# A change to a kernel

A Trainium2 kernel in raw Bass. Each change is traced through the code before it is run; then its result is given, and at the end why.

## The inputs

From the reference program:

~~~python
D_MODEL = 1024
BATCH = 1
SEQ = 256
DEPTH = 2
HEAD_DIM = 64
MOBA_HEADS = 4
DIFF_HEADS = 4
DSA_HEADS = 4
DIFF_V_DIM = 2 * HEAD_DIM
IDX_HEADS = 8
IDX_DIM = 64
MOBA_BLOCK = 256
MOBA_TOPK = 3
DSA_TOPK_MAX = 256
ROPE_THETA = 10000.0
EPS = 1e-6
Q_BLOCK = 128
MOBA_Q_CHUNK = 32
D_FF = -(-8 * D_MODEL // (3 * 256)) * 256
MOBA_W = MOBA_HEADS * HEAD_DIM
DIFF_QK_W = DIFF_HEADS * 2 * HEAD_DIM
DIFF_V_W = DIFF_HEADS * DIFF_V_DIM
DSA_W = DSA_HEADS * HEAD_DIM
IDX_Q_W = IDX_HEADS * IDX_DIM
MIX_W = MOBA_W + DIFF_V_W + DSA_W
IN_COLS = 3 * MOBA_W + 2 * DIFF_QK_W + DIFF_V_W + 3 * DSA_W + IDX_Q_W + IDX_DIM + IDX_HEADS
DEPTH_2 = 1
NEG_INF = -1e30
FORCE_SCORE = 1e4
N_BRANCH = 3
GMLP_WIDTH = 1024
GMLP_GROUPS = 4
GMLP_GROUP_DIM = GMLP_WIDTH // GMLP_GROUPS
GMLP_CHUNK = 128
NSA_HEADS = 16
NSA_KV_GROUPS = 4
NSA_HEAD_DIM = 64
NSA_HPG = NSA_HEADS // NSA_KV_GROUPS
NSA_Q_WIDTH = NSA_HEADS * NSA_HEAD_DIM
NSA_KV_WIDTH = NSA_KV_GROUPS * NSA_HEAD_DIM
CMP_BLOCK = 32
def setup_inputs(seed=0):
    out = dict(first_inputs(seed))
    for name, value in second_inputs(seed + 1).items():
        if name != "x":
            out[name + "_2"] = value
    return out
def setup_inputs(seed=0):
    import zlib
    import numpy as np
    out = dict(_drawn_inputs(seed))
    spreads = {}
    factors = {'gmlp_ln_g_2': 5.362,
     'gmlp_ln_b_2': 5.463,
     'nsa_pe_k_2': 64.0,
     'nsa_pe_v_2': 4.14,
     'rnn_ba_2': 8.0,
     'rnn_bx_2': 3.636,
     'gmlp_bs_2': 3.2,
     'nsa_wk1_2': 3.962,
     'nsa_wk2_2': 3.897}
    for name, (base, spread) in spreads.items():
        noise = np.random.default_rng([zlib.crc32(name.encode()), seed]).standard_normal(out[name].shape)
        drawn = base * np.exp(spread * noise) if base else spread * noise
        out[name] = __import__('jax').numpy.asarray(drawn.astype(out[name].dtype))
    for name, factor in factors.items():
        out[name] = (out[name] * factor).astype(out[name].dtype)
    return out
~~~

## The kernel

This version passes the check below. Parts that the changes do not touch are left out, as marked.

~~~python
from contextlib import ExitStack
import math
import numpy as np
import concourse.bass as bass
from concourse import mybir
F32 = mybir.dt.float32
F32R = mybir.dt.float32r
ALU = mybir.AluOpType
ACT = mybir.ActivationFunctionType
AX = mybir.AxisListType
P = 128
SEQ = 256
RT = SEQ // P
D = 1024
KT = D // P
LAYERS = 2
# ... lines 17 to 20 left out
DFF = 2816
COLS = 512
UNIT = COLS
SLOT = 4 * UNIT
RING = 3
TOPK = 64
IDX_HEADS = 8
FF_STEP = 256
FF_STEPS = DFF // FF_STEP
IQ, DQ, DK, MQ, MK, SQ, SK, IK, IW, VALUES = 0, 512, 1024, 1536, 1792, 2048, 2304, 2560, 2624, 2632
PRODUCTS = ((IQ, 512), (IK, 368), (MQ, 512), (DQ, 512), (DK, 512), (SQ, 512), (IK + 368, 364), (IK + 732, 364))
# ... lines 32 to 48 left out
V_CUTS = {4: (0, 308), 8: (308, 666), 9: (666, 1024)}
CMP = 15
KV_GROUPS = 4
# ... lines 52 to 62 left out
        self.sem, self.n = sem, 0
# ... lines 64 to 70 left out
def block_one_and_two(nc, t):
    ctx = ExitStack()
    with ctx:
        def sb(name, shape, dt=F32):
            return ctx.enter_context(nc.sbuf_tensor(name, shape, dt))
        def sem(name):
            return ctx.enter_context(nc.semaphore(name))
        raw = [sb(f"raw{j}", [P, SLOT]) for j in range(RING)]
# ... lines 79 to 85 stand in the diff
        z = sb("z", [P, RT, Z_COLS])
        headsT = sb("headsT", [P, 21, SEQ])
        probs = sb("probs", [P, 3, COLS])
        probsT = sb("probsT", [P, 3, COLS])
        scr = sb("scr", [P, 2, COLS])
        sqr = sb("sqr", [P, COLS])
        gain = sb("gain", [P, D])
        ident = sb("ident", [P, P])
        causal = sb("causal", [P, 3 * P])
        index = sb("index", [P, 3 * P])
        chosen = index
        rope_c = sb("rope_c", [P, RT, HD])
# ... lines 98 to 105 left out
        flat = [m[:, :, :].rearrange("p k c -> p (k c)")[:, 0:COMP_K * COMP]
                .rearrange("p (j m) -> p j m", m=COMP) for m in mixT]
        flat_f = mix[:, :, :].rearrange("p r c -> p (r c)")[:, 0:COMP_K * COMP]
# ... lines 109 to 114 left out
            par[:, a:b] for a, b in ((0, 4), (4, 36), (36, 44), (44, 52), (52, 60), (60, 68)))
        cmask = index[:, 0:2 * CMP].rearrange("p (r n) -> p r n", r=2)
        any_ok = index[:, 32:33]
        cstat = index[:, 64:96]
# ... lines 119 to 124 stand in the diff
        bn = rope_c[:, :, :].rearrange("p r d -> p (r d)")
        sp = rope_s[:, :, :].rearrange("p r d -> p (r d)")
        lam = sb("lam", [P, 4])
        eps = sb("eps", [P, 1])
        ssq = sb("ssq", [P, 16])
        rs_q = sb("rs_q", [P, RT])
        rs_half = sb("rs_half", [P, RT])
        nmax = sb("nmax", [P, 8])
        sums = sb("sums", [P, 2, 8])
        inv = sb("inv", [P, 8])
        hss = sb("hss", [P, 2, RT, 8])
        hln = sb("hln", [P, RT, 8])
# ... lines 137 to 141 left out
        bank = [ctx.enter_context(nc.psum_tensor(f"bank{i}", [P, COLS], F32)) for i in range(8)]
        raw_loaded = [sem(f"raw_loaded{j}") for j in range(RING)]
        hi_ready = sem("hi_ready")
        lo_ready = sem("lo_ready")
        pool_lo = sem("pool_lo")
        used = sem("used")
# ... lines 148 to 163 left out
        rs_ready = sem("rs_ready")
# ... lines 165 to 170 left out
        turned_lo = sem("turned_lo")
# ... lines 172 to 190 left out
        lam_exp = sem("lam_exp")
        drs = sem("drs")
        blended = sem("blended")
        gu_ready = sem("gu_ready")
# ... lines 195 to 200 stand in the diff
        down_added = sem("down_added")
        out_sem = sem("out_sem")
        free = [sem(f"free{r}") for r in range(2)]
        filled = sem("filled")
# ... lines 205 to 263 left out
        def gate_channels(b, r):
            t = 8 + 4 * (b - 18) + 2 * r
            return headsT[:, t:t + 2, :].rearrange("p a c -> p (a c)")
        def gate_buffer(b):
            return probs if b == 25 else scr
        def merged(r, n):
            return z[:, r, U2 + n * COLS:U2 + (n + 1) * COLS]
        def scr_ik(r):
            return sqr[:, r * P:(r + 1) * P]
        def turned_sets(l, s, b):
            return l * 6 + s if b == 0 else l * 5 + (0, None, 1, 2, 3, 4)[s]
        def free_at(t, i):
# ... lines 276 to 281 stand in the diff
            if b not in V_CUTS:
                return COLS
            lo, hi = V_CUTS[b]
            return hi - lo + (GATES if b == 4 else 0)
# ... lines 286 to 288 left out
        def _(eng):
            def load(t0, i, src):
                n, j = src.shape[1], i % RING
                eng.wait_ge(lo_ready, free_at(t0, i))
# ... lines 293 to 300 left out
            first = t["w1_groups"][0, 0]
# ... lines 302 to 304 left out
            eng.dma_start(raw[0][:, 0:2 * UNIT], first[0, :, 0:2 * UNIT]).then_inc(raw_loaded[0], 16)
            eng.dma_start(x[:, 1, 0:COLS], t["x"][P:2 * P, 0:COLS]).then_inc(x_loaded[0], 16)
            eng.dma_start(raw[1][:, 0:2 * UNIT], first[0, :, 2 * UNIT:4 * UNIT]).then_inc(raw_loaded[1], 16)
            load_x(1)
            eng.dma_start(raw[2][:, 0:2 * UNIT], first[1, :, 0:2 * UNIT]).then_inc(opening_loaded, 16)
            eng.dma_start(raw[2][:, 2 * UNIT:4 * UNIT], first[1, :, 2 * UNIT:4 * UNIT]).then_inc(raw_loaded[2], 16)
# ... lines 311 to 318 left out
            def next_gain(i, src):
                eng.wait_ge(gain_free, i)
                eng.dma_start(gain[:, :], src.partition_broadcast(P)).then_inc(gain_loaded, 16)
# ... lines 322 to 351 left out
            for dst, name in ((small[:, 0:416], "small2"), (par, "channel2")):
                eng.dma_start(dst, t[name]).then_inc(small_loaded, 16)
# ... lines 354 to 378 left out
        def _(eng):
# ... lines 380 to 386 left out
            for c in (0, 2):
                part = causal[:, c * P:(c + 1) * P]
# ... lines 389 to 393 left out
            for l in range(LAYERS):
# ... lines 395 to 438 left out
                for s, (c0, p, gains) in enumerate(zip(HEAD_SETS, HEAD_PRODUCTS, HEAD_GAINS)):
                    eng.wait_ge(prep, l * 5 + 1 + s)
                    for r in range(RT):
                        projected(p, r)
                        src = z[:, r, c0:c0 + COLS].rearrange("p (n d) -> p n d", d=HD)
                        rotate(src, [gain_c[:, r, g, :] for g in gains], [gain_s[:, r, g, :] for g in gains], 8,
                               scale=(l * 4 + s + 1, hrs[:, s % 2, r, :].unsqueeze(2).to_broadcast([P, 8, HD])),
                               last=(r == 1))
# ... lines 447 to 483 left out
        def _(eng):
            def three(out, a, a_cols, j, w, start, stop, first=True, n=COLS):
                wh, wl = whi[j][:, w:w + n], wlo[j][:, w:w + n]
                hi, lo = (s[:, a, a_cols] for s in three.act)
# ... lines 488 to 490 left out
            def chunk(t0, i, k0, nk=4, n=COLS, bank_read=None, between=None, among=None):
                first, last, j = k0 == 0, k0 + nk == KT, i % RING
# ... lines 493 to 515 left out
            def turn_half(i, h, src=mix):
                for r in range(RT):
                    turn_part(i, h, r, src)
# ... lines 519 to 527 left out
            def first_unit(t0, i, r, rows):
                hi, lo = three.act
                wh, wl = whi[0], wlo[0]
# ... lines 531 to 634 left out
            def blend_values(A, c0):
# ... lines 636 to 638 left out
                for r in range(RT):
                    for n in range(2):
                        v = c0 + n * P
                        for kt in range(r + 1):
                            b = 2 * (r + kt) + n
                            mm = eng.matmul(bank[5][:, (2 * r + n) * P:(2 * r + n + 1) * P],
                                            lhsT=probsT[:, b // 4, b % 4 * P:(b % 4 + 1) * P],
                                            rhs=z[:, kt, v:v + P], start=(kt == 0), stop=(kt == r))
                mm.then_inc(pv_ready, 1)
            def attend_values(A, v, dv):
# ... lines 649 to 651 left out
                for r in range(RT):
                    for h in range(4):
                        out = bank[5][:, (4 * r + h) * dv:(4 * r + h + 1) * dv]
                        for kt in range(r + 1):
                            mm = eng.matmul(out, lhsT=probsT[:, r + kt, h * P:(h + 1) * P], rhs=v(kt, h),
# ... lines 657 to 667 stand in the diff
                                turn_row_part(norm, 1, 0)
                                turn_row_part(norm, 1, 1)
# ... lines 670 to 712 stand in the diff
                                           (2 * kk + n) * UNIT, start=(first and kk == 0), stop=False)
                    mm.then_inc(used, 1)
                    three.act = hT
                def last_down(c, i):
                    eng.wait_ge(ff_lo, l * 2 * FF_STEPS + 2 * c + 2)
                    eng.wait_ge(lo_ready, done_at(t0 + c, i))
                    three.act = mixT
                    tiles = [(0, 0), (0, 1), (1, 0), (1, 1)] if following is not None else \
                        [(0, 0), (1, 0), (0, 1), (1, 1)]
                    for q, (n, r) in enumerate(tiles):
                        for kk in range(2):
                            mm = three(bank[2 + 2 * n + r][:, :], kk, slice(r * P, (r + 1) * P), i % RING,
                                       (2 * kk + n) * UNIT, start=False, stop=(kk == 1))
                        mm.then_inc(used if q == 3 else down_ready, 1)
# ... lines 727 to 752 stand in the diff
            eng.wait_ge(row_loaded, 16)
            for h in range(2):
                eng.matmul(bank[4 + h][:, :], lhsT=sqr[0:1, 0:P], rhs=scr[0:1, h, :], start=True, stop=True)\
                   .then_inc(gain_spread, 1)
            turn_half(0, 0)
            for l in range(LAYERS):
                t0, A = l * (CHUNKS1 // RING), l * NGRP
                def row_product(p, j, r, k0=0, k1=4):
                    i, n = 2 * p + 1 + j, PRODUCTS[p][1]
                    three.act = hT
                    if r == 0 and k0 == 0:
                        eng.wait_ge(lo_ready, done_at(t0, i))
# ... lines 765 to 771 left out
                    if r:
                        mm.then_inc(used, 1)
                    elif j:
                        mm.then_inc(half_ready, 1)
                def out_product(n, j, r):
                    i = 17 + 2 * j + n
                    three.act = mixT
                    if r == 0:
                        eng.wait_ge(lo_ready, done_at(t0, i))
                    eng.wait_ge(turned_lo, l * 12 + 4 + 2 * j + r + 1)
# ... lines 782 to 789 left out
                    if r:
                        mm.then_inc(used, 1)
# ... lines 792 to 858 left out
            def product_chunk(b, j, between=None, among=None):
                bank_read = lambda r: eng.wait_ge(free[r], product(b) - (b == 8))
# ... lines 861 to 1086 left out
        def _(eng):
            def split_hi(t0, i, n=SLOT):
                j = i % RING
                eng.wait_ge(raw_loaded[j], 16 * (t0 + i // RING) + 16)
                eng.wait_ge(used, free_at(t0, i))
                eng.activation(whi[j][:, 0:n], raw[j][:, 0:n], ACT.Copy).then_inc(hi_ready, 1)
            def norm_stats():
# ... lines 1094 to 1098 left out
                eng.activation(ssq[:, 4:6], ssq[:, 2:4], ACT.Exp, scale=-0.5).then_inc(rs_ready, 1)
            def turned_hi_copy(i, dst, scale=1.0, halves=(0, 1), rows=(0, 1)):
                for h in halves:
                    for r in rows:
                        eng.wait_ge(turned, i * 4 + 2 * h + r + 1)
                        eng.activation(dst[0][:, 4 * h:4 * h + 4, r * P:(r + 1) * P],
                                       bank[6 + r][:, :].rearrange("p (k c) -> p k c", k=4),
                                       ACT.Copy, scale=scale).then_inc(turned_hi, 1)
            def copy_z(l, p, r):
# ... lines 1108 to 1110 left out
                else:
                    eng.wait_ge(used, done_at(l * (CHUNKS1 // RING), 2 * p + 2))
# ... lines 1113 to 1117 left out
            def square_heads(l, s, r):
# ... lines 1119 to 1122 left out
                eng.activation(scr[:, r, :], z[:, r, c0:c0 + COLS], ACT.Square).then_inc(squares, 1)
# ... lines 1124 to 1130 left out
            def heads_copy(l, s, b):
# ... lines 1132 to 1134 left out
                eng.activation(headsT[:, t0:t0 + m, :], bank[6 + b][:, 0:m * SEQ].rearrange("p (m c) -> p m c", m=m),
                               ACT.Copy).then_inc(heads_copied[b], 1)
# ... lines 1137 to 1142 left out
            def attend_exp(A, par, tiles=(0, 1, 2), in_bank=True):
                eng.wait_ge(o_done, A + 1)
                for u in tiles:
# ... lines 1146 to 1148 left out
                    for h in heads:
                        c = h if u == 0 else 4 + 2 * h + u - 1
                        part = probs[:, u, h * keys:(h + 1) * keys]
# ... lines 1152 to 1158 left out
            def attend_copy(A, *tiles):
                for n, u in enumerate(tiles or (1, 0)):
                    eng.wait_ge(pT_ready, 3 * A + (u if tiles else 2 * n) + 1)
                    eng.wait_ge(pv_ready, A + 1)
                    eng.activation(probsT[:, u, :], bank[2 + u][:, :], ACT.Copy).then_inc(pT_act, 1)
            def blend_copy(A):
                eng.wait_ge(pT_ready, 3 * A + 2)
                eng.wait_ge(pv_ready, A + 1)
                eng.activation(probsT[:, 0, :], bank[2][:, :], ACT.Copy).then_inc(pT_act, 2)
            def diff_stats(l, i):
                W = 2 * HD
                eng.wait_ge(pv_ready, l * NGRP + i + 2)
                for c in range(4):
                    act(eng.activation(sqr[:, c * W:(c + 1) * W], bank[5][:, c * W:(c + 1) * W], ACT.Square,
                                       scale=inv[:, 2 * c:2 * c + 1], accum_out=dstat[:, c:c + 1]))
                act.wait(eng)
                act(eng.activation(ssq[:, 6:10], dstat[:, 0:4], ACT.Ln, bias=eps[:, 0:1], scale=1.0 / W))
# ... lines 1176 to 1215 stand in the diff
                eng.preload_act_table_set(LN_EXP)
            def opening_split():
                first, second = slice(0, 2 * UNIT), slice(2 * UNIT, 4 * UNIT)
                eng.wait_ge(opening_loaded, 16)
                eng.wait_ge(used, free_at(0, 2))
                eng.activation(whi[2][:, first], raw[2][:, first], ACT.Copy).then_inc(opening_hi, 1)
                eng.wait_ge(raw_loaded[2], 16)
                eng.activation(whi[2][:, second], raw[2][:, second], ACT.Copy).then_inc(hi_ready, 1)
            eng.preload_act_table_set(LN_EXP)
            eng.sem_inc(pT_act, 2)
            split_hi(0, 0, 2 * UNIT)
# ... lines 1227 to 1234 left out
            for l in range(LAYERS):
                t0, A = l * (CHUNKS1 // RING), l * NGRP
                hi = lambda p, j: split_hi(t0, 2 * p + 1 + j, 4 * PRODUCTS[p][1])
                if l:
                    split_hi(t0, 2)
                    eng.wait_ge(down_added, 4 * l)
# ... lines 1241 to 1244 left out
                eng.wait_ge(rs_ready, 2 * l + 1)
# ... lines 1246 to 1271 left out
            def whole(b, r):
                if r == 0:
                    eng.wait_ge(half_ready, half_of(b))
                else:
                    eng.wait_ge(used, done_at(T2, chunk2(b, 1)))
            def take(b, r, dst, func, n=COLS, scale=ssq[:, 4:4 + RT]):
                whole(b, r)
                eng.activation(dst, bank[r][:, 0:n], func, scale=scale[:, r:r + 1]).then_inc(free[r], 1)
            def take_v(b, r, c0=0):
                lo, hi = V_CUTS[b]
# ... lines 1282 to 1284 left out
            def fill_copy(n, count, t0):
                eng.wait_ge(filled, count)
                eng.activation(headsT[:, t0:t0 + 2, :], bank[6][:, :].rearrange("p (m c) -> p m c", m=2),
                               ACT.Copy).then_inc(read67[0], 1)
# ... lines 1289 to 1318 left out
                for r in range(RT):
                    eng.wait_ge(free[r], product(b) + 1)
                    act(eng.activation(gate_channels(b, r), gate_channels(b, r), ACT.Gelu_apprx_tanh))
            def turned_row_hi(r, h):
# ... lines 1323 to 1330 stand in the diff
                if n == 0:
                    act(eng.activation(ssq[:, 12 + r:13 + r], ssq[:, 8 + r:9 + r], ACT.Identity, bias=eps[:, 0:1],
                                       scale=1.0 / D))
            post_square.calls = 0
            def post_scale(r, dst):
                act.wait(eng)
                act(eng.activation(ssq[:, 2 + r:3 + r], ssq[:, 10 + r:11 + r], ACT.Ln, bias=ssq[:, 12 + r:13 + r],
                                   scale=1.0 / D))
                act.wait(eng)
                return eng.activation(dst, ssq[:, 2 + r:3 + r], ACT.Exp, scale=-0.5)
            def row_stats(src, junk):
# ... lines 1342 to 1346 left out
                eng.activation(ssq[:, 4:6], ssq[:, 2:4], ACT.Exp, scale=-0.5).then_inc(rs_ready, 1)
            hi2(0, 1)
            eng.wait_ge(down_added, 4 * LAYERS)
            norm_stats()
            turned_hi_copy(6, hT, halves=(1,))
            eng.wait_ge(rs_ready, 2 * LAYERS + 1)
# ... lines 1353 to 1357 left out
            eng.activation(rs_row, bank[2][:, 0:SEQ], ACT.Copy).then_inc(rs_row_ready, 1)
# ... lines 1359 to 1361 left out
            eng.activation(flat[0].rearrange("p j m -> p (j m)"), flat_f, ACT.Copy).then_inc(flat_hi, 1)
# ... lines 1363 to 1382 left out
            eng.activation(hidT, bank[7][:, 0:4 * COMP], ACT.Copy).then_inc(read67[1], 1)
# ... lines 1384 to 1404 left out
            eng.activation(probsT[:, 0, :], bank[2][:, :], ACT.Copy).then_inc(cT_act, 1)
# ... lines 1406 to 1455 left out
            eng.activation(headsT[:, 0:8, :], headsT[:, 0:8, :], ACT.Sqrt).then_inc(root_ready, 1)
# ... lines 1457 to 1460 left out
            eng.wait_ge(used, done_at(T2, chunk2(23, 1)))
            for h in range(2):
                eng.wait_ge(yc_ready, h + 1)
                eng.activation(mixT[0][:, 4 * h:4 * h + 4, :], headsT[:, 4 * h:4 * h + 4, :], ACT.Copy).then_inc(yc_hi, 1)
# ... lines 1465 to 1480 left out
            post_scale(0, ssq[:, 14:15]).then_inc(post_ready, 1)
# ... lines 1482 to 1485 left out
            post_square(1, 1, bank[1][:, :])
            post_scale(1, ssq[:, 15:16]).then_inc(post_ready, 1)
# ... lines 1488 to 1492 left out
            ffn(T2, CHUNKS2, LAYERS, 5, ffn_stats, False)
            for r in range(RT):
                for n in range(2):
                    if 2 * r + n < 3:
# ... lines 1497 to 1504 stand in the diff
                j = i % RING
                eng.wait_ge(hi_ready, t0 * RING + i + 1)
                eng.tensor_tensor(wlo[j][:, 0:n], raw[j][:, 0:n], whi[j][:, 0:n].bitcast(F32),
                                  ALU.subtract).then_inc(lo_ready, 1)
            def lo_from_pool(n):
                eng.wait_ge(pool_lo, n)
                eng.sem_inc(lo_ready, 1)
            def gain_rows(r, h, g=gain):
                cols = slice(h * COLS, (h + 1) * COLS)
                eng.tensor_tensor(mix[:, r, cols], x[:, r, cols], g[:, cols], ALU.mult).then_inc(rows_ready, 1)
            def gained(n, r, src, dst, g, nth=0):
# ... lines 1516 to 1518 left out
            def turned_row_lo(r, h):
                eng.wait_ge(turned_hi, 40 + 2 * r + h + 1)
                cols = slice(r * P, (r + 1) * P)
                eng.tensor_tensor(hT[1][:, 4 * h:4 * h + 4, cols], bank[6 + h][:, :].rearrange("p (k c) -> p k c", k=4),
                                  hT[0][:, 4 * h:4 * h + 4, cols].bitcast(F32), ALU.subtract).then_inc(turned_lo, 1)
            def turned_lo_copy(i, dst, scale=None, halves=(0, 1), rows=(0, 1)):
                for h in halves:
                    for r in rows:
# ... lines 1527 to 1537 left out
                        ins.then_inc(turned_lo, 1)
            def lambda_sums(l):
# ... lines 1540 to 1544 left out
                eng.tensor_reduce(lam[:, 0:2], scr[:, 0, 0:2 * HD].rearrange("p (a d) -> p a d", a=2), AX.X,
                                  ALU.add).then_inc(lam_sum, 1)
            def index_key(l):
# ... lines 1548 to 1555 left out
                eng.tensor_tensor(sqr[:, 0:2 * P].rearrange("p (r a d) -> p r a d", r=RT, a=2),
                                  key.unsqueeze(2).to_broadcast([P, RT, 2, HD]), turned_key[:, :, :].unsqueeze(2).to_broadcast([P, RT, 2, HD]),
                                  ALU.add).then_inc(key_ready, 1)
# ... lines 1559 to 1564 left out
            def head_sums(l, s, r):
# ... lines 1566 to 1568 left out
                eng.tensor_reduce(hss[:, s % 2, r, :], scr[:, r, :].rearrange("p (n d) -> p n d", d=HD), AX.X,
                                  ALU.add).then_inc(ssq_ready, 1)
            def index_sum(l, u):
# ... lines 1572 to 1574 left out
                for i, h in enumerate(index_heads(u)):
                    part, w = probs[:, u % 3, i * keys:(i + 1) * keys], z[:, r, IW + h:IW + h + 1]
# ... lines 1577 to 1602 left out
            def attend_mask(A, mask, tiles=(0, 1, 2)):
                for u in tiles:
# ... lines 1605 to 1607 left out
                    part = probs[:, u, :].rearrange("p (n k) -> p n k", n=n)
                    raw_scores = bank[2 + u][:, :].rearrange("p (n k) -> p n k", n=n)
                    if u and mask is causal:
                        part = raw_scores
# ... lines 1612 to 1624 left out
                    eng.tensor_reduce(top, part, AX.X, ALU.max, negate=True).then_inc(masked, 1)
            def attend_copy(A, nth=3):
                eng.wait_ge(pT_ready, 3 * A + nth)
                eng.wait_ge(pv_ready, A + 1)
                eng.tensor_copy(probsT[:, 2, :], bank[4][:, :]).then_inc(pT_dve, 1)
# ... lines 1630 to 1666 left out
            def blend_copy(A):
                eng.wait_ge(pT_ready, 3 * A + 3)
                eng.wait_ge(pv_ready, A + 1)
                eng.tensor_copy(probsT[:, 1, 0:2 * P], bank[3][:, 0:2 * P]).then_inc(pT_dve, 1)
            def diff_norm(l, i):
# ... lines 1672 to 1676 left out
                for r in range(RT):
                    for n in range(2):
                        c, at = 2 * r + n, i * SEQ + n * W
                        ins = eng.scalar_tensor_tensor(out=mix[:, r, at:at + W], in0=bank[5][:, c * W:(c + 1) * W],
                                                       scalar=dstat[:, 4 + c:5 + c], in1=sub_g[:, :], op0=ALU.mult,
                                                       op1=ALU.mult)
                        if r and n:
# ... lines 1684 to 1724 stand in the diff
                def whole(q):
                    if q < 3:
                        eng.wait_ge(down_ready, l * 3 + q + 1)
                    else:
                        eng.wait_ge(used, done_at(t0, i0 + 3 * FF_STEPS - 1))
                if following is None:
                    eng.wait_ge(gain_loaded, 16 * 8)
                    for q, (n, r) in enumerate(((0, 0), (1, 0), (0, 1), (1, 1))):
                        if q == 2:
                            dve.wait(eng)
                            eng.wait_ge(rs_ready, 7)
# ... lines 1736 to 1743 stand in the diff
                    post_add(1, 1)
                else:
                    for n, r in ((0, 0), (0, 1), (1, 0), (1, 1)):
                        if n and not r:
# ... lines 1748 to 1754 stand in the diff
                        if n == 0 and r == 0:
                            eng.wait_ge(gain_loaded, 16 * (2 * l + 2))
                        gain_rows(r, n)
            eng.wait_ge(const_ready, 5)
            eng.sem_inc(lo_ready, RING)
            eng.sem_inc(pT_dve, 1)
            eng.sem_inc(o_done, 2)
            def opening_rows(h):
                eng.wait_ge(gain_spread, h + 1)
                for r in range(RT):
                    eng.wait_ge(x_first if h == 0 and r == 0 else x_loaded[h], 16)
                    cols = slice(h * COLS, (h + 1) * COLS)
                    eng.tensor_tensor(mix[:, r, cols], x[:, r, cols], bank[4 + h][:, :], ALU.mult).then_inc(rows_ready, 1)
# ... lines 1768 to 1775 left out
            eng.tensor_tensor(wlo[2][:, 0:2 * UNIT], raw[2][:, 0:2 * UNIT], whi[2][:, 0:2 * UNIT].bitcast(F32),
                              ALU.subtract).then_inc(opening_lo, 1)
            for l in range(LAYERS):
                t0, A = l * (CHUNKS1 // RING), l * NGRP
                lo = lambda p, j: split_lo(t0, 2 * p + 1 + j, 4 * PRODUCTS[p][1])
# ... lines 1781 to 1786 left out
                def add_out(n, r):
                    if r == 0:
                        eng.wait_ge(half_ready, l * HALVES + 8 + n + 1)
                    else:
                        eng.wait_ge(used, done_at(t0, 19 + n))
                    if n == 0 and r == 0:
                        eng.wait_ge(gain_loaded, 16 * (2 * l + 1))
                    part = x[:, r, n * COLS:(n + 1) * COLS]
                    eng.tensor_tensor(part, part, bank[2 * n + r][:, :], ALU.add).then_inc(out_added, 1)
# ... lines 1796 to 1800 left out
                if l == 0:
                    eng.wait_ge(hi_ready, 3)
                    second = slice(2 * UNIT, 4 * UNIT)
                    eng.tensor_tensor(wlo[2][:, second], raw[2][:, second], whi[2][:, second].bitcast(F32),
                                      ALU.subtract).then_inc(lo_ready, 1)
# ... lines 1806 to 1852 left out
            def blocks(v, first):
                dst = flat_f.rearrange("p (j v g n) -> p j v g n", v=2, g=KV_GROUPS, n=CMP)
# ... lines 1855 to 1875 left out
            def group_out(i):
# ... lines 1877 to 1888 left out
                part = mix[:, :, g * SEQ:(g + 1) * SEQ]
                dve(eng.tensor_tensor(part, part, sqr[:, :].rearrange("p (r c) -> p r c", r=2), ALU.add))
                dve.wait(eng)
            def merge(b):
                n = (b // 2) % 2 if b < 24 else b - 26
                first, gate = b < 16, gate_buffer(b - 1 if b < 26 else b - 2)
                for r in range(RT):
                    whole(b, r)
                    eng.wait_ge(free[r], product(b))
                    dst = merged(r, n) if first else gate[:, r, :]
# ... lines 1899 to 1905 left out
            def scale_channels(b):
                for r in range(RT):
                    whole(b, r)
                    dst = stage(b, r) if b < 18 else gate_channels(b, r)
                    eng.tensor_tensor(dst.rearrange("p (q c) -> p q c", q=2), bank[r][:, :].rearrange("p (q c) -> p q c", q=2),
                                      rs_row.unsqueeze(1).to_broadcast([P, 2, SEQ]), ALU.mult).then_inc(free[r], 1)
            def convolve(b):
                for q in range(4):
# ... lines 1914 to 1916 left out
                    src, dst = stage(b, r)[:, (q % 2) * SEQ:(q % 2 + 1) * SEQ], channels(c)
# ... lines 1918 to 1990 left out
            for h in range(4):
                part = slice(32 * h, 32 * h + 32)
# ... lines 1993 to 2233 left out
def ffn_layout(gate, up, down):
# ... lines 2235 to 2239 left out
    first = gu[0]
    loop = np.concatenate([gu[1:], dn[:-1, None]], 1)
    last = dn[-1]
# ... lines 2243 to 2311 left out
~~~

## The check

Each version is built for the chip and then run in the instruction-level simulator with its race detector on. The run must end, and the outputs must be finite and agree with the reference within bounds. A version can fail by a data race, a semaphore race, a deadlock, NaN or inf, wrong values, a read of memory that it has not written, or a refusal by the build. The simulator fills memory that was never written with NaN and refuses most reads of bytes that still belong to an earlier tile.

## Change 1, to the kernel above

~~~diff
--- before.py
+++ after.py
@@ -79,7 +79,8 @@
         whi = [sb(f"whi{j}", [P, SLOT], F32R) for j in range(RING)]
         wlo = [sb(f"wlo{j}", [P, SLOT], F32R) for j in range(RING)]
         x = sb("x", [P, RT, D])
-        hT = [sb(f"hT_{s}", [P, KT, SEQ], F32R) for s in ("hi", "lo")]
+        hT_both = sb("hT_both", [P, 2, KT, SEQ], F32R)
+        hT = [hT_both[:, s] for s in range(2)]
         mixT = [sb(f"mixT_{s}", [P, KT, SEQ], F32R) for s in ("hi", "lo")]
         ffT = [sb(f"ffT_{s}", [P, 2, SEQ], F32R) for s in ("hi", "lo")]
         mix = sb("mix", [P, RT, D])
@@ -119,6 +120,12 @@
         ccoef = index[:, 96:128]
         w_s = gain_c[:, :, :, :].rearrange("p a b c -> p (a b c)")[:, 0:4 * P].rearrange("p (g t) -> p g t", g=4)
         hidT = probsT[:, 2, 0:4 * COMP]
+        ff_raw = probsT[:, 0:2, 0:FF_STEP]
+        ff_gate = probsT[:, 0:2, FF_STEP:2 * FF_STEP]
+        ff_up = headsT[:, 0:2, :]
+        ff_prod = headsT[:, 2:4, :]
+        ff_rs = headsT[:, 4, :]
+        ff_bank = (0, 1, 6, 7)
         ffn_gain = headsT[:, 16:20, :].rearrange("p a b -> p (a b)")
         both_gain = headsT[:, 8:12, :].rearrange("p a b -> p (a b)")
         rs_row = gain_c[:, :, :, :].rearrange("p a b c -> p (a b c)")[:, 4 * P:4 * P + SEQ]
@@ -195,6 +202,10 @@
         silu_ready = sem("silu_ready")
         gu_free = sem("gu_free")
         ff_turned = sem("ff_turned")
+        ff_scaled = sem("ff_scaled")
+        ff_ready = sem("ff_ready")
+        ff_rs_turned = sem("ff_rs_turned")
+        ff_rs_ready = sem("ff_rs_ready")
         ff_hi = sem("ff_hi")
         ff_lo = sem("ff_lo")
         down_ready = sem("down_ready")
@@ -276,6 +287,12 @@
             return t * RING + i + 1
         def done_at(t, i):
             return t * RING + i + RING + 1
+        def rows_freed(l):
+            return l * (2 + 4 * (FF_STEPS - 1))
+        def blocks_freed(l, c):
+            return rows_freed(l) + 2 + 4 * (c - 1)
+        def pairs_done(l, c):
+            return l * 2 * (FF_STEPS - 1) + 2 * (c - 1)
         def chunk2(b, j):
             return CHUNKS2 + j if b == 30 else ORDER2.index((b, j))
         def width2(b):
@@ -657,11 +674,8 @@
                                             start=(kt == 0), stop=(kt == r))
                 mm.then_inc(pv_ready, 1)
             def ffn(t0, i0, l, norm, bank_read, following=None):
-                def gate_up(c):
-                    is_first, is_second = (isinstance(c, int) and c == n for n in (0, 1))
-                    out = bank[4:6] if is_first else bank[0:2]
-                    i = i0 if is_first else i0 - 1
-                    t = t0 + c
+                def first_rows():
+                    out = bank[4:6]
                     def tile(r, k0, i, turn_at=0):
                         for k in range(4):
                             if k and k == turn_at:
@@ -670,43 +684,57 @@
                             mm = three(out[r][:, :], k0 + k, slice(r * P, (r + 1) * P), i % RING, k * UNIT,
                                        start=(k0 + k == 0), stop=(k0 + k == 7))
                         return mm
-                    eng.wait_ge(lo_ready, done_at(t, i))
-                    if is_first and following is None:
+                    eng.wait_ge(lo_ready, done_at(t0, i0))
+                    if following is None:
                         for r in range(RT):
                             eng.wait_ge(turned_lo, norm * 4 + 2 * r + 1)
-                            mm = tile(r, 0, i)
+                            mm = tile(r, 0, i0)
                             if r == 0:
-                                eng.wait_ge(lo_ready, done_at(t, i + 1))
+                                eng.wait_ge(lo_ready, done_at(t0, i0 + 1))
                             else:
                                 mm.then_inc(used, 1)
                             eng.wait_ge(turned_lo, norm * 4 + 2 * r + 2)
-                            tile(r, 4, i + 1, 0 if r else 2).then_inc(used if r else gu_ready, 1)
+                            tile(r, 4, i0 + 1, 0 if r else 2).then_inc(used if r else gu_ready, 1)
                         return
-                    if is_first:
-                        tile(0, 0, i)
-                        turn_half(norm, 1)
-                        tile(1, 0, i).then_inc(used, 1)
-                        eng.wait_ge(turned_lo, norm * 4 + 4)
+                    tile(0, 0, i0)
+                    turn_half(norm, 1)
+                    tile(1, 0, i0).then_inc(used, 1)
+                    eng.wait_ge(turned_lo, norm * 4 + 4)
+                    eng.wait_ge(lo_ready, done_at(t0, i0 + 1))
+                    tile(0, 4, i0 + 1).then_inc(gu_ready, 1)
+                    tile(1, 4, i0 + 1).then_inc(used, 1)
+                def block_half(b, k0, i):
+                    wh, wl = whi[i % RING], wlo[i % RING]
+                    for k in range(k0, k0 + 4):
+                        w = slice((k - k0) * UNIT + b * P, (k - k0) * UNIT + (b + 1) * P)
+                        eng.matmul(bank[ff_bank[b]][:, :], lhsT=wh[:, w], rhs=hT_both[:, :, k, :],
+                                   start=(k == 0), stop=False)
+                        mm = eng.matmul(bank[ff_bank[b]][:, 0:SEQ], lhsT=wl[:, w], rhs=hT_both[:, 0, k, :],
+                                        start=False, stop=(k == 7))
+                    return mm
+                def gate_up(c):
+                    i = i0 - 1
+                    eng.wait_ge(lo_ready, done_at(t0 + c, i))
+                    if isinstance(c, int) and c == 1:
+                        for r in range(RT):
+                            bank_read(r)
                     else:
-                        for r in range(RT):
-                            if is_second:
-                                bank_read(r)
-                            else:
-                                eng.wait_ge(gu_free, l * 2 * FF_STEPS + 2 * c - 1 + r)
-                            mm = tile(r, 0, i)
-                        mm.then_inc(used, 1)
-                        if is_second:
-                            turn(0)
-                    eng.wait_ge(lo_ready, done_at(t, i + 1))
-                    tile(0, 4, i + 1).then_inc(gu_ready, 1)
-                    tile(1, 4, i + 1).then_inc(used, 1)
-                def down(c, i, first, between=None):
+                        eng.wait_ge(gu_free, blocks_freed(l, c))
+                    for b in range(4):
+                        mm = block_half(b, 0, i)
+                    mm.then_inc(used, 1)
+                    if isinstance(c, int) and c == 1:
+                        turn_first()
+                    eng.wait_ge(lo_ready, done_at(t0 + c, i + 1))
+                    for b in range(4):
+                        block_half(b, 4, i + 1).then_inc(used if b == 3 else gu_ready, 1)
+                def down(c, i, first):
                     eng.wait_ge(ff_lo, l * 2 * FF_STEPS + 2 * c + 2)
                     eng.wait_ge(lo_ready, done_at(t0 + c, i))
+                    if first:
+                        eng.wait_ge(ff_rs_ready, l + 1)
                     three.act = ffT
                     for kk in range(2):
-                        if between and kk == 1:
-                            between()
                         for n in range(2):
                             for r in range(RT):
                                 mm = three(bank[2 + 2 * n + r][:, :], kk, slice(r * P, (r + 1) * P), i % RING,
@@ -727,26 +755,25 @@
                         if following is not None and q >= 2:
                             turn_part(following, 0, q - 2)
                     three.act = hT
-                def turn(c):
+                def turn_first():
                     for r in range(RT):
-                        eng.wait_ge(gu_free, l * 2 * FF_STEPS + 2 * c + 1 + r)
+                        eng.wait_ge(gu_free, rows_freed(l) + 1 + r)
                         for k in range(2):
-                            mm = eng.transpose(bank[6 + r][:, k * P:(k + 1) * P],
+                            mm = eng.transpose(bank[2 + r][:, k * P:(k + 1) * P],
                                                probs[:, r, k * P:(k + 1) * P], ident[:, :])
                         mm.then_inc(ff_turned, 1)
+                    for r in range(RT):
+                        mm = eng.transpose(bank[2][:, SEQ + r * P:SEQ + (r + 1) * P],
+                                           ssq[:, 4 + r:5 + r].to_broadcast([P, P]), ident[:, :])
+                    mm.then_inc(ff_rs_turned, 1)
                 three.act = hT
-                gate_up(0)
+                first_rows()
                 gate_up(1)
                 down(0, i0 + 4, True)
-                turn(1)
-                with eng.Fori(2, FF_STEPS - 1) as c:
+                with eng.Fori(2, FF_STEPS) as c:
                     gate_up(c)
                     down(c - 1, i0 + 4, False)
-                    turn(c)
-                last = FF_STEPS - 1
-                gate_up(last)
-                down(last - 1, i0 + 4, False, between=lambda: turn(last))
-                last_down(last, i0 + 2)
+                last_down(FF_STEPS - 1, i0 + 2)
             eng.wait_ge(const_ready, 5)
             eng.sem_inc(used, RING)
             eng.sem_inc(pv_ready, 1)
@@ -1176,40 +1203,52 @@
                 act.wait(eng)
                 eng.activation(dstat[:, 4:8], ssq[:, 6:10], ACT.Exp, scale=-0.5).then_inc(drs, 1)
             def ffn(t0, i0, l, norm, stats, more):
-                def step(c, out=bank, first=False, last=False):
-                    dst = mixT if last else ffT
-                    i = i0 - 1
-                    split_hi(t0 + c, i + 3)
-                    early = first and l == LAYERS
-                    if first:
-                        stats()
-                        if early:
-                            split_hi(t0 + c, i + 4)
-                        eng.preload_act_table(ACT.Silu)
+                def first_rows():
+                    i, early = i0 - 1, l == LAYERS
+                    split_hi(t0, i + 3)
+                    stats()
+                    if early:
+                        split_hi(t0, i + 4)
+                    eng.preload_act_table(ACT.Silu)
                     for r in range(RT):
                         if r == 0:
                             eng.wait_ge(rs_ready, norm + 1)
-                            eng.wait_ge(gu_ready, l * FF_STEPS + c + 1)
+                            eng.wait_ge(gu_ready, l * (1 + 3 * (FF_STEPS - 1)) + 1)
                         else:
-                            eng.wait_ge(used, done_at(t0 + c, i0 + 1 if first else i0))
-                        eng.activation(sqr[:, r * FF_STEP:(r + 1) * FF_STEP], out[r][:, 0:FF_STEP],
+                            eng.wait_ge(used, done_at(t0, i0 + 1))
+                        eng.activation(sqr[:, r * FF_STEP:(r + 1) * FF_STEP], bank[4 + r][:, 0:FF_STEP],
                                        ACT.Silu, scale=ssq[:, 4 + r:5 + r]).then_inc(silu_ready, 1)
-                    if not last:
-                        if not early:
-                            split_hi(t0 + c, i + 4)
-                    elif more:
-                        split_hi(t0 + c, i + 4, 2 * UNIT)
+                    if not early:
+                        split_hi(t0, i + 4)
                     for r in range(RT):
-                        n = l * 2 * FF_STEPS + 2 * c + r
-                        eng.wait_ge(ff_turned, n + 1)
-                        eng.activation(dst[0][:, 0:2, r * P:(r + 1) * P],
-                                       bank[6 + r][:, 0:2 * P].rearrange("p (k c) -> p k c", k=2),
+                        eng.wait_ge(ff_turned, l * 2 + r + 1)
+                        eng.activation(ffT[0][:, 0:2, r * P:(r + 1) * P],
+                                       bank[2 + r][:, 0:2 * P].rearrange("p (k c) -> p k c", k=2),
                                        ACT.Copy).then_inc(ff_hi, 1)
-                    if not last:
-                        split_hi(t0 + c, i + 5)
-                    elif more:
-                        split_hi(t0 + c, i + 5, 2 * UNIT)
-                step(0, bank[4:6], first=True)
+                    eng.wait_ge(ff_rs_turned, l + 1)
+                    eng.activation(ff_rs, bank[2][:, SEQ:2 * SEQ], ACT.Copy).then_inc(ff_rs_ready, 1)
+                    split_hi(t0, i + 5)
+                def step(c, last=False):
+                    i, done = i0 - 1, pairs_done(l, c)
+                    split_hi(t0 + c, i + 3)
+                    for b in range(2):
+                        eng.wait_ge(ff_scaled, done + b + 1)
+                        eng.activation(ff_gate[:, b, :], ff_raw[:, b, :], ACT.Silu).then_inc(silu_ready, 1)
+                    if last:
+                        if more:
+                            split_hi(t0 + c, i + 4, 2 * UNIT)
+                        for b in range(2):
+                            eng.wait_ge(ff_ready, done + b + 1)
+                            eng.activation(mixT[0][:, b, :], ff_prod[:, b, :], ACT.Copy).then_inc(ff_hi, 1)
+                        if more:
+                            split_hi(t0 + c, i + 5, 2 * UNIT)
+                        return
+                    split_hi(t0 + c, i + 4)
+                    eng.wait_ge(ff_ready, done + 2)
+                    eng.wait_ge(used, done_at(t0 + c - 1, i0 + 4))
+                    eng.activation(ffT[0][:, :, :], ff_prod, ACT.Copy).then_inc(ff_hi, 2)
+                    split_hi(t0 + c, i + 5)
+                first_rows()
                 with eng.Fori(1, FF_STEPS - 1) as c:
                     step(c)
                 step(FF_STEPS - 1, last=True)
@@ -1323,8 +1362,8 @@
                 eng.wait_ge(turned, 40 + 2 * r + h + 1)
                 eng.activation(hT[0][:, 4 * h:4 * h + 4, r * P:(r + 1) * P],
                                bank[6 + h][:, :].rearrange("p (k c) -> p k c", k=4), ACT.Copy).then_inc(turned_hi, 1)
-            def post_square(n, r, src):
-                eng.activation(z[:, r, 2 * D + n * COLS:2 * D + (n + 1) * COLS], src, ACT.Square,
+            def post_square(n, r, src, scale=1.0):
+                eng.activation(z[:, r, 2 * D + n * COLS:2 * D + (n + 1) * COLS], src, ACT.Square, scale=scale,
                                accum_out=ssq[:, 8 + 2 * n + r:9 + 2 * n + r]).then_inc(squared, 1)
                 post_square.calls += 1
                 eng.wait_ge(squared, post_square.calls)
@@ -1497,8 +1536,8 @@
                         eng.wait_ge(down_ready, LAYERS * 3 + 2 * r + n + 1)
                     else:
                         eng.wait_ge(used, done_at(T2, CHUNKS2 + 3 * FF_STEPS - 1))
-                    post_square(n, r, bank[2 + 2 * n + r][:, :])
-                post_scale(r, ssq[:, 4 + r:5 + r]).then_inc(rs_ready, 1)
+                    post_square(n, r, bank[2 + 2 * n + r][:, :], ssq[:, 4 + r:5 + r])
+                post_scale(r, ssq[:, 14 + r:15 + r]).then_inc(rs_ready, 1)
         @block.vector
         def _(eng):
             def split_lo(t0, i, n=SLOT):
@@ -1684,41 +1723,68 @@
                             ins.then_inc(o_done, 1)
                         else:
                             dve(ins)
-            def post_add(h, r, c=4):
+            def post_add(h, r, c=14):
                 cols = slice(h * COLS, (h + 1) * COLS)
                 eng.scalar_tensor_tensor(out=x[:, r, cols], in0=mix[:, r, cols], scalar=ssq[:, c + r:c + r + 1],
                                          in1=x[:, r, cols], op0=ALU.mult, op1=ALU.add).then_inc(x_added, 1)
             def ffn(t0, i0, l, norm, following):
-                def step(c, out=bank, last=False):
-                    dst = mixT if last else ffT
-                    i = i0 - 1
-                    early = isinstance(c, int) and c == 0 and l == LAYERS
+                def first_rows():
+                    i, early = i0 - 1, l == LAYERS
+                    split_lo(t0, i + 3)
+                    if early:
+                        split_lo(t0, i + 4)
+                    for r in range(RT):
+                        eng.wait_ge(silu_ready, l * 2 * FF_STEPS + r + 1)
+                        eng.tensor_tensor(probs[:, r, 0:FF_STEP], bank[4 + r][:, FF_STEP:2 * FF_STEP],
+                                          sqr[:, r * FF_STEP:(r + 1) * FF_STEP], ALU.mult).then_inc(gu_free, 1)
+                    if not early:
+                        split_lo(t0, i + 4)
+                    for r in range(RT):
+                        eng.wait_ge(ff_hi, l * 2 * FF_STEPS + r + 1)
+                        eng.tensor_tensor(ffT[1][:, 0:2, r * P:(r + 1) * P],
+                                          bank[2 + r][:, 0:2 * P].rearrange("p (k c) -> p k c", k=2),
+                                          ffT[0][:, 0:2, r * P:(r + 1) * P].bitcast(F32), ALU.subtract)\
+                           .then_inc(ff_lo, 1)
+                    split_lo(t0, i + 5)
+                def halves_sum(b, out):
+                    eng.tensor_reduce(out, bank[ff_bank[b]][:, :].rearrange("p (s c) -> p c s", s=2), AX.X,
+                                      ALU.add).then_inc(gu_free, 1)
+                def step(c, last=False):
+                    i, done = i0 - 1, pairs_done(l, c)
+                    ready = l * (1 + 3 * (FF_STEPS - 1)) + 1 + 3 * (c - 1)
                     split_lo(t0 + c, i + 3)
-                    if early:
-                        split_lo(t0 + c, i + 4)
-                    for r in range(RT):
-                        n = l * 2 * FF_STEPS + 2 * c + r
-                        if r == 0:
-                            eng.wait_ge(rs_ready, norm + 1)
-                        eng.wait_ge(silu_ready, n + 1)
-                        eng.scalar_tensor_tensor(out=probs[:, r, 0:FF_STEP], in0=out[r][:, FF_STEP:2 * FF_STEP],
-                                                 scalar=ssq[:, 4 + r:5 + r], in1=sqr[:, r * FF_STEP:(r + 1) * FF_STEP],
-                                                 op0=ALU.mult, op1=ALU.mult).then_inc(gu_free, 1)
-                    if not last and not early:
-                        split_lo(t0 + c, i + 4)
-                    for r in range(RT):
-                        n = l * 2 * FF_STEPS + 2 * c + r
-                        eng.wait_ge(ff_hi, n + 1)
-                        eng.tensor_tensor(dst[1][:, 0:2, r * P:(r + 1) * P],
-                                          bank[6 + r][:, 0:2 * P].rearrange("p (k c) -> p k c", k=2),
-                                          dst[0][:, 0:2, r * P:(r + 1) * P].bitcast(F32), ALU.subtract)\
-                           .then_inc(ff_lo, 1)
-                    if not last:
-                        split_lo(t0 + c, i + 5)
-                    elif following is not None:
-                        split_lo(t0 + c, i + 4, 2 * UNIT)
-                        split_lo(t0 + c, i + 5, 2 * UNIT)
-                step(0, bank[4:6])
+                    for b in range(2):
+                        eng.wait_ge(gu_ready, ready + b + 1)
+                        halves_sum(b, ff_raw[:, b, :])
+                        eng.wait_ge(gu_free, blocks_freed(l, c) + b + 1)
+                        eng.tensor_tensor(ff_raw[:, b, :], ff_raw[:, b, :], ff_rs, ALU.mult).then_inc(ff_scaled, 1)
+                    for b in range(2):
+                        if b == 0:
+                            eng.wait_ge(gu_ready, ready + 3)
+                        else:
+                            eng.wait_ge(used, done_at(t0 + c, i + 1))
+                        halves_sum(2 + b, ff_up[:, b, :])
+                        eng.wait_ge(gu_free, blocks_freed(l, c) + 3 + b)
+                        eng.wait_ge(silu_ready, l * 2 * FF_STEPS + 2 * c + b + 1)
+                        eng.tensor_tensor(ff_prod[:, b, :], ff_up[:, b, :], ff_gate[:, b, :], ALU.mult)\
+                           .then_inc(ff_ready, 1)
+                    hi_count = l * 2 * FF_STEPS + 2 * c
+                    if last:
+                        for b in range(2):
+                            eng.wait_ge(ff_hi, hi_count + b + 1)
+                            eng.tensor_tensor(mixT[1][:, b, :], ff_prod[:, b, :], mixT[0][:, b, :].bitcast(F32),
+                                              ALU.subtract).then_inc(ff_lo, 1)
+                        if following is not None:
+                            split_lo(t0 + c, i + 4, 2 * UNIT)
+                            split_lo(t0 + c, i + 5, 2 * UNIT)
+                        return
+                    split_lo(t0 + c, i + 4)
+                    eng.wait_ge(ff_hi, hi_count + 2)
+                    eng.tensor_tensor(ffT[1][:, :, :], ff_prod, ffT[0][:, :, :].bitcast(F32), ALU.subtract)\
+                       .then_inc(ff_lo, 2)
+                    split_lo(t0 + c, i + 5)
+                first_rows()
+                eng.wait_ge(ff_rs_ready, l + 1)
                 with eng.Fori(1, FF_STEPS - 1) as c:
                     step(c)
                 step(FF_STEPS - 1, last=True)
@@ -1736,8 +1802,9 @@
                             post_add(0, 0)
                             post_add(1, 0)
                         eng.wait_ge(squared, 4 + q + 1)
-                        dve(eng.tensor_tensor(mix[:, r, n * COLS:(n + 1) * COLS], bank[2 + 2 * n + r][:, :],
-                                              gain[:, n * COLS:(n + 1) * COLS], ALU.mult))
+                        dve(eng.scalar_tensor_tensor(out=mix[:, r, n * COLS:(n + 1) * COLS], in0=bank[2 + 2 * n + r][:, :],
+                                                     scalar=ssq[:, 4 + r:5 + r], in1=gain[:, n * COLS:(n + 1) * COLS],
+                                                     op0=ALU.mult, op1=ALU.mult))
                     dve.wait(eng)
                     eng.wait_ge(rs_ready, 8)
                     post_add(0, 1)
@@ -1748,7 +1815,8 @@
                             turned_lo_copy(following, hT, halves=(0,), rows=(0,))
                         whole(2 * n + r)
                         part = x[:, r, n * COLS:(n + 1) * COLS]
-                        eng.tensor_tensor(part, part, bank[2 + 2 * n + r][:, :], ALU.add).then_inc(down_added, 1)
+                        eng.scalar_tensor_tensor(out=part, in0=bank[2 + 2 * n + r][:, :], scalar=ssq[:, 4 + r:5 + r],
+                                                 in1=part, op0=ALU.mult, op1=ALU.add).then_inc(down_added, 1)
                         if n and r:
                             turned_lo_copy(following, hT, halves=(0,), rows=(1,))
                         eng.wait_ge(down_added, l * 4 + 2 * n + r + 1)
~~~

### Trace

1. Hunks in order.
- `hT_both` [P,2,KT,SEQ] replaces the two `hT` tensors.
- New views: `ff_raw`, `ff_gate` in `probsT[:, 0:2]`; `ff_up`, `ff_prod`, `ff_rs` in `headsT[:, 0:5]`; `ff_bank` = (0,1,6,7).
- Four new semaphores: `ff_scaled`, `ff_ready`, `ff_rs_turned`, `ff_rs_ready`.
- Counters `rows_freed` (42l), `blocks_freed`, `pairs_done` (20l + 2(c-1)).
- Tensor `ffn`: `first_rows`, `block_half`, new `gate_up`, `turn_first` into banks 2 and 3, loop to 11, `turn(c)` removed.
- Scalar `ffn`: `first_rows`, `step`, copy to `ff_rs`.
- `post_square` takes a scale; final `post_scale` writes `ssq[:, 14+r]`.
- Vector `ffn`: `halves_sum`, products in the new views; `post_add` default c=14; row scale moved after the down product.

2. Counts, l=0. `gu_free`: 2 in `first_rows`, 4 per step, total 42 = `rows_freed(1)`. `gate_up(2)` waits 6, the value after the four reduces of step 1; `gate_up(10)` waits 38 = 2+36. `gu_ready`: 1 + 3·10 = 31 per layer; step 1 waits 2, 3, 4; step 10 waits 29, 30, 31. `silu_ready`, `ff_hi`, `ff_lo`: 2 + 2·10 = 22 per layer, matching `l * 2 * FF_STEPS`. `down(1)` waits `ff_lo` 4, reached by the single `+2` of step 1; `hi_count + 2` = 4 is reached by the `+2` on `ff_hi`. The last step waits 21 and 22, raised one at a time. `ff_turned` is now 2 per layer, waited at 2l+r+1. All agree.

3. Can the ring deadlock? Relative chunk numbers: `first_rows` uses 0, 1; `gate_up(c)` uses 3c-1, 3c; `down(c-1)` uses 3c+1. `split_hi` of chunk n needs `used` for chunk n-3. Scalar step c splits 3c+2 (needs the first half of gate c), runs the Silus (need gate c whole), splits 3c+3, waits `done_at(t0 + c - 1, i0 + 4)`, the use of chunk 3c+1, copies `ffT`, splits 3c+4. Chunk 3c+1 was split at the end of step c-1, so `down(c-1)` does not depend on step c. Around `turn_first`: it needs `gu_free` 1, 2 from vector `first_rows`, which precede the chunk 3 split; chunk 2 is split first. `down(0)` needs chunk 4 and `ff_rs_ready`, both produced in scalar `first_rows` after `ff_rs_turned`. No cycle.

4. `block_half` in PSUM. k=0 writes all 512 columns of the bank with `start=True`; the `wl` matmul adds on columns 0:256; the second half continues with `start=False` in the same bank. One group per bank, four banks, none shared with `down`'s banks 2 to 5. `halves_sum` adds the halves: hi·hi + lo·hi + hi·lo. The values are consistent with `three`.

5. First write of banks 6 and 7 in `gate_up(1)`. `gate_up(1)` waits `lo_ready` and `bank_read` before it. The earlier readers are `turned_hi_copy` and `turned_lo_copy`; `eng.wait_ge(turned_lo, norm * 4 + 4)` in `first_rows` covers them, since each lo copy follows its hi copy. In the `following is None` branch the waits reach `norm * 4 + 4` at r=1. Closed.

6. First write of banks 2 and 3 by `turn_first`. Earlier they were first written by `down(0)`. The prior reader `add_out` precedes the vector multiplies that raise `gu_free` in vector order, and its results feed `x`, hence the turns that `turned_lo` covers. `add_out(1, 1)` on bank 3 feeds half 1 of `mix`, turned before `turned_lo` reaches `norm*4+4`. For the third `ffn` the readers lie in left-out lines.

7. Bank 2 inside `turn_first`, access by access.
- PE: two transposes into `bank[2][:, 0:256]`, `ff_turned` → 1.
- PE: two transposes into `bank[3]`, after `gu_free` 2, `ff_turned` → 2.
- PE: two transposes into `bank[2][:, 256:512]`, `ff_rs_turned` → 1, with no wait in front.
- Scalar: `eng.wait_ge(ff_turned, l * 2 + r + 1)` with r=0, then the Copy from `bank[2][:, 0:256]`.

What keeps the scalar read of bank 2 apart from the last two PE writes into bank 2? The scalar read waits only `ff_turned` ≥ 1, raised before those transposes are issued. PE waits for neither `ff_hi` nor `ff_lo` before them. All 128 partitions are involved on both sides, so every quadrant overlaps. The Trainium skill, page PSUM — Partial Sum Buffer, states that two engines on one bank and quadrant at once collide even at disjoint columns, and that guarding must go by bank, not address. These two accesses are unordered.

8. Further pairs on the same bank. Vector r=0 reads `bank[2][:, 0:256]` after `ff_hi` ≥ 1; that too is unordered against the PE writes to columns 256:512. Scalar then reads `bank[2][:, SEQ:2 * SEQ]` after `ff_rs_turned` only, with no wait on `ff_lo`, so it can coincide with the vector read of the same bank; the same page counts read against read as a collision. The old code gave each turn its own bank 6+r with scalar then vector chained by `ff_hi`. The missing order appears in layer 0, on the first `ffn`.

9. Is the broadcast operand legal? `ssq[:, 4 + r:5 + r].to_broadcast([P, P])` has a zero step along the free dimension as a transpose input; the Trainium skill does not say whether PE refuses it, and the builder's behaviour is not printed. A refusal is possible, not shown. Its data are ordered: `rs_ready` → Silu → `silu_ready` → `gu_free` → PE.

10. SBUF views in the steps.
- `ff_raw` rewritten at step c+1: the Silus of step c completed before `silu_ready`, which vector waited in step c. The in-place multiply waits `gu_free` for its own reduce.
- `ff_gate` rewritten by Silu c+1 after `ff_scaled`; scalar waited `ff_ready` done+2 in step c.
- `ff_up` rewritten in step c+1: vector waited `ff_hi`, which follows `ff_ready`.
- `ff_prod` rewritten after the vector subtract read it: same engine, with a chain `ff_lo` → `down(c)` that step c+1 does not wait on; only queue order holds, a second possible report of the same class.
- `ffT` overwrite: `used` for `down(c-1)` is waited by scalar, and vector follows `ff_hi`.
- `ff_rs` is written before `ff_rs_ready`, which vector waits ahead of the loop.

11. Row scale. The up branch drops `rs` in all steps and the down sum is scaled once by `ssq[:, 4+r]`, which is linear and equal. `post_scale` now writes 14+r, leaving 4+r intact for the `gain` product; `post_add` reads 14+r after `rs_ready` 7, 8. `norm_stats` rewrites `ssq[:, 4:6]` after `down_added` in the printed places.

12. Weighing. Counts, ring and arithmetic close. The bank 2 accesses in steps 7 and 8 lack an ordering on every schedule and are met in the first feed-forward block. A build refusal of the broadcast transpose would come earlier but is not shown by any printed line. The forecast is a data race, a PSUM bank conflict on `bank[2]`.

Verdict before the run: it fails with a data race (chance of passing: 24 in 100).

### Result

The version failed with a data race.

~~~text
PsumBankConflict: PSUM bank conflict (core 0): Activation READ(bank2) and the earlier PE WRITE(bank2) both use PSUM bank 2, partitions 0-31, and nothing orders them: the earlier instruction is PE instruction #778 and engine Activation is only synchronized with PE instructions through #774.
Prior Instruction I-1676 :  PE Matmult out=[dt.float32@bank2_set+384:[[512, 128], [1, 128]]] in=[dt.float32@ident_set:[[128, 128], [1, 128]], dt.float32@ssq_set+5:[[16, 128], [0, 128]]] start_tensor_calc=True stop_tensor_calc=True is_transpose=True tile_size=(128, 128) tile_position=(0, 0)  update:S[ff_rs_turned]++1
Current Instruction I-6058 : ACT Activation wait:S[ff_turned]>=1 out=[dt.float32r@ffT_hi_set:[[512, 128], [256, 2], [1, 128]]] in=[dt.float32@bank2_set:[[512, 128], [1, 256]], 0, 1, 0] func=ActivationFunctionType.Copy  update:S[ff_hi]++1
~~~

## Trying a fix

Step 7 found this fault; step 8 found its later pairs. PE #778 (I-1676, `bank2_set+384`, `ff_rs_turned`) meets I-6058's `ff_turned` ≥ 1 read, Activation synchronized only through #774. The row-scale transposes need another bank: bank 4, already drained under `gu_free`, also separates step 8's reads.

~~~diff
--- before.py
+++ after.py
@@ -764,5 +764,5 @@
                         mm.then_inc(ff_turned, 1)
                     for r in range(RT):
-                        mm = eng.transpose(bank[2][:, SEQ + r * P:SEQ + (r + 1) * P],
+                        mm = eng.transpose(bank[4][:, r * P:(r + 1) * P],
                                            ssq[:, 4 + r:5 + r].to_broadcast([P, P]), ident[:, :])
                     mm.then_inc(ff_rs_turned, 1)
@@ -1227,5 +1227,5 @@
                                        ACT.Copy).then_inc(ff_hi, 1)
                     eng.wait_ge(ff_rs_turned, l + 1)
-                    eng.activation(ff_rs, bank[2][:, SEQ:2 * SEQ], ACT.Copy).then_inc(ff_rs_ready, 1)
+                    eng.activation(ff_rs, bank[4][:, 0:SEQ], ACT.Copy).then_inc(ff_rs_ready, 1)
                     split_hi(t0, i + 5)
                 def step(c, last=False):
~~~

PE passes `gu_free` 1 and 2 before these transposes, so the Silu and vector reads of bank 4 are over. `ff_rs_turned` orders the copy, and `down(0)` waits `ff_rs_ready` before writing bank 4. No count or size changes. Hidden faults remain possible: the queue-ordered rewrite of `ff_prod`, the right half of `block_half` whose last matmul has `stop=False`, and readers in left-out lines. Passing is more likely than not. Chance of passing: 68 in 100.

The patched version passed the check.

The run confirms that moving both the scale transposes and the `ff_rs` Copy to `bank[4]` clears the report and lets the outputs agree; the patched version was not run on a chip. It cures the fault: the accesses no longer share a bank, no wait is added, and no part of the change is given up. Another bank was not strictly needed, as the try has it: waits that order these accesses would also satisfy the rule. The two hunks were tested only together.

## Why change 1 failed

The deciding rule, from the Trainium skill's page PSUM — Partial Sum Buffer, is that order is needed per bank and quadrant, even at disjoint columns. A chip would be harmed when the accesses overlap: that page states that it raises `PSUM_COLLISION` and that colliding reads mostly return wrong data. Before the change `ffn` transposed no scale: there `ssq[:, 4 + r:5 + r]` entered as a per-partition scalar, so no PE write in that bank followed the signalled one until PE had waited `ff_lo`, which comes after both readers.

The trace in hindsight. Step 7 decided it. Three details were false, none deciding. Step 3 says that the Silus need gate `c` whole; through `ff_scaled` they need only blocks 0 and 1 of `gate_up(c)`. Step 3 also says the vector products that raise `gu_free` precede the chunk 3 split; in the third `ffn`, where `early` holds, `split_lo(t0, i + 4)` comes first, and that split needs only the use of chunk 0, so no cycle arises. Step 10 says only queue order holds for the `ff_prod` rewrite; VectorE also runs `eng.wait_ge(gu_free, blocks_freed(l, c) + 3 + b)` before the product of step c+1, a wait on its own reduce, issued after the subtract of step c. The try repeats this point where it calls the rewrite queue-ordered. Those lines stand unchanged in the patched version and drew no report. The further pairs of step 8 vanish there, since columns 256 to 511 of bank 2 are no longer used by the row scale. Step 9's doubt is settled for the build, which accepted the broadcast transpose; its behaviour on a chip is not run. Step 6 rested on left-out lines for the third `ffn`, and step 5 on the partly omitted `turned_lo_copy`. Step 5 also leaves out `turned_row_hi` and `turned_row_lo`, which read banks 6 and 7 too; their calls stand in left-out lines.

To carry over. When a change packs a second TensorE output into spare columns of a PSUM bank, check that any two accesses by different engines to one bank and quadrant, two reads included, are ordered one way or the other, even where their columns are disjoint.
